# A change to a kernel

A Trainium2 kernel in Tile. Each change is traced through the code before it is run; then its result is given, and at the end why.

## The inputs

From the reference program:

~~~python
D_MODEL = 2048
BATCH = 1
SEQ = 512
DEPTH = 1
N_META = 16
CONV_W = D_MODEL // 2
N_CONV_GROUPS = 16
CONV_K = 3
RWKV_W = D_MODEL // 2
HEAD_N = 64
N_RWKV_HEADS = RWKV_W // HEAD_N
DECAY_LORA = 96
AAA_LORA = 96
GATE_LORA = 256
D_FF = 5632
FFN_K = 3
RMS_EPS = 1e-6
GN_EPS = 64e-5
DECAY_SCALE = math.exp(-0.5)
CONV_COLS = 3 * CONV_W
RWKV_COLS = 3 * RWKV_W + DECAY_LORA + AAA_LORA + GATE_LORA
IN_COLS = CONV_COLS + RWKV_COLS
kernel_name = "hymba_conv_rwkv7_hybrid_layer"
_drawn_inputs = setup_inputs
def setup_inputs(seed: int = 0) -> dict:
    key = jax.random.key(seed)
    ks = jax.random.split(key, 24)
    f32 = jnp.float32
    nrm = lambda k, shape, s: jax.random.normal(k, shape, f32) * s
    d = D_MODEL
    return {
        "x": nrm(ks[0], (BATCH, SEQ, d), 1.0),
        "meta_tokens": nrm(ks[1], (N_META, d), 1.0),
        "g_pre_mix": 1.0 + nrm(ks[2], (d,), 0.05),
        "w_in": nrm(ks[3], (d, IN_COLS), d ** -0.5),
        "conv_w": nrm(ks[4], (CONV_K, CONV_W), CONV_K ** -0.5),
        "mu_rwkv": jax.random.uniform(ks[5], (RWKV_COLS,), f32, 0.1, 0.9),
        "w_decay_up": nrm(ks[6], (DECAY_LORA, RWKV_W), 0.1 * DECAY_LORA ** -0.5),
        "w0": nrm(ks[7], (RWKV_W,), 0.5) - 0.5,
        "a_up": nrm(ks[8], (AAA_LORA, RWKV_W), 0.1 * AAA_LORA ** -0.5),
        "a0": nrm(ks[9], (RWKV_W,), 0.1),
        "g_up": nrm(ks[10], (GATE_LORA, RWKV_W), GATE_LORA ** -0.5),
        "k_k": 0.85 + nrm(ks[11], (RWKV_W,), 0.05),
        "k_a": 1.0 + nrm(ks[12], (RWKV_W,), 0.05),
        "r_k": nrm(ks[13], (N_RWKV_HEADS, HEAD_N), 0.1),
        "ln_x_w": 1.0 + nrm(ks[14], (RWKV_W,), 0.05),
        "ln_x_b": nrm(ks[15], (RWKV_W,), 0.02),
        "w_out": nrm(ks[16], (CONV_W + RWKV_W, d), (CONV_W + RWKV_W) ** -0.5),
        "g_post_mix": 1.0 + nrm(ks[17], (d,), 0.05),
        "g_pre_ffn": 1.0 + nrm(ks[18], (d,), 0.05),
        "w_gate_up": nrm(ks[19], (d, 2 * D_FF), d ** -0.5),
        "conv_ffn": nrm(ks[20], (FFN_K, D_FF), FFN_K ** -0.5),
        "w_down": nrm(ks[21], (D_FF, d), D_FF ** -0.5),
        "g_post_ffn": 1.0 + nrm(ks[22], (d,), 0.05),
    }
def setup_inputs(seed=0):
    import zlib
    import numpy as np
    out = dict(_drawn_inputs(seed))
    spreads = {}
    factors = {'w_decay_up': 8.0,
     'a_up': 3.415,
     'a0': 2.672,
     'k_k': 8.0,
     'ln_x_w': 3.116,
     'ln_x_b': 7.673}
    for name, (base, spread) in spreads.items():
        noise = np.random.default_rng([zlib.crc32(name.encode()), seed]).standard_normal(out[name].shape)
        drawn = base * np.exp(spread * noise) if base else spread * noise
        out[name] = __import__('jax').numpy.asarray(drawn.astype(out[name].dtype))
    for name, factor in factors.items():
        out[name] = (out[name] * factor).astype(out[name].dtype)
    return out
~~~

## The kernel

This version passes the check below. Parts that the changes do not touch are left out, as marked.

~~~python
import math
import concourse.bass as bass
import concourse.tile as tile
from concourse import mybir
F32 = mybir.dt.float32
F32R = mybir.dt.float32r
AF = mybir.ActivationFunctionType
ALU = mybir.AluOpType
AX = mybir.AxisListType
PSUM = bass.MemoryType.PSUM
DRAM = bass.MemoryType.DRAM
D = 2048
SEQ = 512
META = 16
L = SEQ + META
KT = D // 128
CW = 1024
NP = 8
C = 32
NC = 17
LP = NC * C
T0 = META - 2
TY = L - T0
FF = 5632
NF = FF // 128
GF = 4
NG = NF // GF
EPS = 1e-6
GN_EPS = 64e-5
DS = math.exp(-0.5)
COLS = {}
NCOL = 0
for _n, _w in (("g_pre", KT), ("mu", 28), ("w0", NP), ("a0", NP), ("k_k", NP), ("k_a", NP), ("r_k", NP),
               ("lnw", NP), ("lnb", NP), ("conv_w", 3 * NP), ("g_post", KT), ("g_ffn", KT),
               ("conv_ffn", 3 * NF), ("g_post_ffn", KT)):
    COLS[_n] = NCOL
    NCOL += _w
T_WD, T_AD, T_GD, T_K, T_R, T_V, T_CC, T_CH, T_CB = 0, 1, 2, 4, 12, 20, 28, 36, 44
# ... lines 39 to 51 stand in the diff
    nc = tc.nc
    V, S, G, PE, SP = nc.vector, nc.scalar, nc.gpsimd, nc.tensor, nc.sync
    from contextlib import ExitStack
    ctx = ExitStack()
    cp = ctx.enter_context(tc.tile_pool(name="cp", bufs=1))
    ap = ctx.enter_context(tc.tile_pool(name="ap", bufs=1))
    wp = ctx.enter_context(tc.tile_pool(name="wp", bufs=2))
    mp = ctx.enter_context(tc.tile_pool(name="mp", bufs=2, space=PSUM))
# ... lines 60 to 81 stand in the diff
        V.tensor_tensor(out=lo, in0=raw, in1=hi.bitcast(F32), op=ALU.subtract)
        return hi, lo
    def gemm(src, mov, spans, first=None, into=None, kept=None, parts=1):
        for ku in range(KT // 4):
            if kept is not None:
                hi, lo = kept[ku]
            else:
                hi, lo = wload(src[ku], into and into[ku]) if ku or first is None else first
            for k4 in range(4):
                k = ku * 4 + k4
                ws = slice(k4 * 128, k4 * 128 + 128)
                xh, xl = mov[k]
                for pi, (w, x) in enumerate(((hi, xh), (hi, xl), (lo, xh))):
                    for o, a, b in spans:
                        PE.matmul(o, w[:, ws], x[:, a:b], start=(k == 0 and pi == 0),
                                  stop=(k == KT - 1 and pi == 2))
                    if pi == 2 or parts == 3:
                        yield
    def run(g):
        for _ in g:
            pass
    def split(x, hi, lo, scale=None):
        if scale is None:
            S.copy(hi, x)
            V.tensor_tensor(out=lo, in0=x, in1=hi.bitcast(F32), op=ALU.subtract)
        else:
            S.activation(out=hi, in_=x, func=AF.Copy, scale=scale)
            V.scalar_tensor_tensor(out=lo, in0=x, scalar=scale, in1=hi.bitcast(F32), op0=ALU.mult, op1=ALU.subtract)
    def a_tiles(k, n):
        hi = ap.tile([128, L], F32R, name=f"ahi{k}")
        lo = ap.tile([128, L], F32R, name=f"alo{k}")
        return hi[:, :n], lo[:, :n]
    def rsqrt_guess(m, r, q):
        S.activation(out=r, in_=m, func=AF.Abs_reciprocal_sqrt)
        S.activation(out=q, in_=r, func=AF.Square)
        V.tensor_tensor(out=q, in0=m, in1=q, op=ALU.mult)
    def rms(ss, r, m, q, psp, tag, pb=2):
        n = r.shape[-1]
        ps = psp.tile([128, 512], F32, name="psn", tag=tag, bufs=pb)[:, :n]
        for i, x in enumerate(ss):
            PE.matmul(ps, ones, x, start=(i == 0), stop=(i == len(ss) - 1))
        V.tensor_scalar(out=m, in0=ps, scalar1=1.0 / D, scalar2=EPS, op0=ALU.mult, op1=ALU.add)
        rsqrt_guess(m, r, q)
        V.tensor_scalar(out=q, in0=q, scalar1=-0.5, scalar2=1.5, op0=ALU.mult, op1=ALU.add)
        V.tensor_tensor(out=r, in0=r, in1=q, op=ALU.mult)
    HL = ((0, 264), (264, 528))
# ... lines 128 to 133 stand in the diff
            G.memset(t, 0.0)
            SUV.append(t)
        AT = p1.tile([128, 2, NC, C], F32, name="AT")
        xs = []
        ss = []
        for k in range(KT):
            xr = p1.tile([128, LP], F32, name="krv"[k % 3], bufs=2)[:, :L]
            SP.dma_start(xr, I["xT"][k])
            if k == 1:
                SP.dma_start(par[:, KT:], I["par"][:, KT:])
                V.tensor_scalar(out=omu[:, :28], in0=par[:, COLS["mu"]:COLS["mu"] + 28], scalar1=-1.0, scalar2=1.0,
                                op0=ALU.mult, op1=ALU.add)
# ... lines 146 to 152 stand in the diff
            split(xr, hi, lo, pc("g_pre", k))
            xs.append((hi, lo))
            sq = p1.tile([128, LP], F32, name=("sg", "al", "t1", "t2", "t3", "Pi")[k if k < 2 else 2 + k % 4])[:, :L]
            S.activation(out=sq, in_=xr, func=AF.Square)
            if k < 2:
                ss.append(sq)
            else:
                (G, V)[k % 2].tensor_tensor(out=ss[k % 2], in0=ss[k % 2], in1=sq, op=ALU.add)
        norm1 = []
        def inproj(t, halves, into=None):
            ps = mp.tile([128, 2, 512], F32, name="mps")
            yield from gemm(I["w_in"][t], xs, [(ps[:, i, :b - a], a, b) for i, (a, b) in enumerate(halves)],
                            first if t == 0 else None, into, None, 1 if t in (T_WD, T_AD) else PARTS)
            return ps
        def evac(ps, t0, o, halves):
            rstd = norm1[0]
            if halves[0][1] - halves[0][0] == halves[1][1] - halves[1][0]:
                n = halves[0][1] - halves[0][0]
                a = halves[0][0]
                V.tensor_tensor(out=o[:, a - t0:a - t0 + 2 * n].rearrange("p (a b) -> p a b", a=2),
                                in0=ps[:, :, :n], in1=rstd[:, a:a + 2 * n].rearrange("p (a b) -> p a b", a=2),
                                op=ALU.mult)
            else:
                for i, (a, b) in enumerate(halves):
                    V.tensor_tensor(out=o[:, a - t0:b - t0], in0=ps[:, i, :b - a], in1=rstd[:, a:b], op=ALU.mult)
        def shift(ps, mi, o):
# ... lines 179 to 181 left out
            G.memset(zm[:, 0:1], 0.0)
            S.activation(out=zm[:, 1:], in_=z, func=AF.Copy, scale=pc("mu", mi))
            V.scalar_tensor_tensor(out=o, in0=z, scalar=omu[:, mi:mi + 1], in1=zm[:, :L], op0=ALU.mult, op1=ALU.add)
        def shifted(t, o):
            shift((yield from inproj(t, HL)), t, o)
        blkr = p1.tile([128, 128], F32R, name="blkr")
        V.tensor_copy(blkr, blk)
        def parts(x, hi, lo):
            split(x[:, :L], hi[:, :L], lo[:, :L])
            return hi, lo
        def blocksum(x):
            for a, b in HL:
                yield a, b, auxmm([(blkr, x[0]), (blkr, x[1])], a, b)
        def rtile(name):
            return p1.tile([128, LP], F32R, name=name)
        def auxmm(terms, a, b):
            ps = aux.tile([128, 512], F32, name="aux")
            for i, (w, x) in enumerate(terms):
                PE.matmul(ps[:, :b - a], w, x[:, a:b], start=(i == 0), stop=(i == len(terms) - 1))
# ... lines 201 to 203 left out
        def lora_in(t):
            if t == T_WD:
                wad = p1.tile(xr_shape, F32R, name="XR", bufs=2).rearrange("p a b c d -> p (a b c d)")
                wd, ad = inproj(t, HL), inproj(T_AD, HL, [
                    (wad[:, 1024 * i:1024 * i + 512], wad[:, 1024 * i + 512:1024 * i + 1024]) for i in range(KT // 4)])
                for _ in range(KT):
                    next(wd)
                    yield
                    if _ >= LAG:
                        next(ad)
                        yield
                for _ in range(max(0, LAG - LATE)):
                    next(ad)
                    yield
                ps0 = yield from wd
                rstd = p1.tile([128, L], F32, name="rstd")
                m, q = p1.tile([128, LP], F32, name="t1"), p1.tile([128, LP], F32, name="t2")
                for a, b in HL:
                    rms([x[:, a:b] for x in ss], rstd[:, a:b], m[:, a:b], q[:, a:b], aux, "aux")
                norm1.append(rstd)
# ... lines 224 to 228 left out
                S.activation(out=o, in_=o, func=AF.Tanh)
                split(o, *lox[0])
                o = tb[:, L:2 * L]
                shift((yield from ad), T_AD, o)
                split(o, *lox[1])
            else:
                o = p1.tile([128, 2 * C * C + C], F32, name="tb")[:, :L]
                yield from shifted(t, o)
                S.activation(out=o, in_=o, func=AF.Sigmoid)
                split(o, *lox[2 + t - T_GD])
        lsp = [[dp.tile([128, L], F32, name=f"l{n}{P}") for n in range(4)] for P in range(NP)]
        def lora(P, n):
# ... lines 241 to 243 left out
            raw, hi, lo = p1.tile([128, 256], F32, name="lr")[:, :m], w[:, :m], w[:, 512:512 + m]
            SP.dma_start(raw, I["lora"][P, :, 128 * n:128 * n + m])
            split(raw, hi, lo)
            terms = []
            for k in range(m // 128):
                x, ws = lox[n + k], slice(128 * k, 128 * k + 128)
                terms += [(hi[:, ws], x[0]), (hi[:, ws], x[1]), (lo[:, ws], x[0])]
            o = p1.tile([128, L], F32, name="lo")
            for a, b in HL:
                ps = auxmm(terms, a, b)
                if n < 2:
                    S.activation(out=o[:, a:b], in_=ps, func=AF.Sigmoid, bias=pc(("w0", "a0")[n], P))
# ... lines 256 to 268 left out
        def prep(P):
# ... lines 270 to 291 left out
            t1 = p1.tile([128, LP], F32, name="t1")
# ... lines 293 to 297 left out
            x = parts(t1, rtile("t3"), rtile("t2"))
            yield 0, PD1
            t2 = p1.tile([128, LP], F32, name="t2")
            for a, b, ps in blocksum(x):
                V.tensor_scalar(out=t2[:, a:b], in0=ps, scalar1=1e-24, scalar2=None, op0=ALU.max)
            t3 = p1.tile([128, LP], F32, name="t3")
# ... lines 304 to 318 left out
            br = p1.tile([128, LP], F32, name="t3")
            V.scalar_tensor_tensor(out=br[:, :L], in0=r[:, :L], scalar=pc("r_k", P), in1=k[:, :L], op0=ALU.mult, op1=ALU.mult)
            x = parts(br, rtile("t1"), rtile("t2"))
# ... lines 322 to 376 left out
        def inverse(s):
# ... lines 378 to 383 left out
            H = C // 2
            tb = p1.tile([128, 2 * C * C + C], F32, name="tb")[:NQ]
            bb, tt = tb[:, :C * C + C], tb[:, C * C:]
# ... lines 387 to 483 left out
        def head_norm(P, tags):
            def room(i, dtype=F32):
                return p1.tile([128, L if tags[i] == "lo" else LP], dtype, name=tags[i])
# ... lines 487 to 502 left out
            t1 = room(1)
# ... lines 504 to 506 left out
            t2 = room(2)
# ... lines 508 to 510 left out
            t3 = room(3)
# ... lines 512 to 515 left out
                bv = p1.tile([128, L], F32, name="lo")
# ... lines 517 to 519 left out
                g = p1.tile([128, L], F32, name="lo")
# ... lines 521 to 523 left out
            else:
                o = p1.tile([128, LP], F32, name="k", bufs=2)[:, T0:L]
                V.scalar_tensor_tensor(out=o, in0=yc[:, T0:], scalar=pc("lnb", P), in1=g[:, T0:], op0=ALU.add,
# ... lines 527 to 530 left out
        def conv(j):
            zc = p1.tile([128, TY + 2], F32, name="zm")
            evac((yield from inproj(T_CC + j, HC)), T0 - 2, zc, HC)
            zh = p1.tile([128, TY + 2], F32, name="z", bufs=2)
            evac((yield from inproj(T_CH + j, HC)), T0 - 2, zh, HC)
            G.tensor_tensor(out=zc, in0=zc, in1=zh, op=ALU.mult)
            HB = ((T0, T0 + 258), (T0 + 258, L))
            ps = yield from inproj(T_CB + j, HB)
            u = p1.tile([128, TY], F32, name="lo")
            S.activation(out=u, in_=zc[:, 0:TY], func=AF.Copy, scale=pc("conv_w", j))
            for i in (1, 2):
                V.scalar_tensor_tensor(out=u, in0=zc[:, i:i + TY], scalar=pc("conv_w", i * NP + j), in1=u,
                                       op0=ALU.mult, op1=ALU.add)
            zb = p1.tile([128, TY], F32, name="z", bufs=2)
            evac(ps, T0, zb, HB)
            G.tensor_tensor(out=u, in0=u, in1=zb, op=ALU.mult)
            if j < NP - 1:
                SP.dma_start(ysp[j], u)
# ... lines 549 to 553 left out
        def task(name, gen, after, rank):
            tasks.append([rank, name, gen, after, 0.0])
        loras = [("lora", i, n) for i in range(NP) for n in range(3)]
        for P in range(NP):
# ... lines 558 to 563 left out
            if p:
                task(("inv", s), inverse(s), [("prep", P)], 0)
                task(("ahead", s), ahead(s), [("inv", s)] + (loras if s == 0 else [("half", s - 1)]), 0)
# ... lines 567 to 569 left out
                else:
                    task(("last", 0), head_norm(P - 1, ("sg", "t1", "t2", "t3")), [("scan", s)], 2)
                    task(("last", 1), head_norm(P, ("al", "kk", "Pi", "lo")), [("scan", s)], 2)
# ... lines 573 to 579 left out
        held = None
        while tasks or any(fills) or cur:
# ... lines 582 to 585 left out
            if go:
# ... lines 587 to 591 left out
                try:
                    with tc.high_priority(offset=0 if new and t[1][0] in ("ahead", "scan") else HP):
                        cost, delay = next(t[2])
                    if t[1][0] == "scan" and ("half", t[1][1]) in st:
                        done["half", t[1][1]] = now
# ... lines 597 to 606 left out
            if cur is None:
                for q in fills:
                    if q and all(a in done for a in q[0][2]):
                        cur = q.pop(0)
                        break
            if cur is None:
                now = max(now + 0.1, min(t[4] for t in ready))
                continue
            try:
                next(cur[1])
                now += FC if cur[0][0] == "lorain" and cur[0][1] == 0 else FC / PARTS
            except StopIteration:
                done[cur[0]] = now + PO
                cur = None
        ys = []
        for i, k in enumerate(KORD):
            if k in ylast:
                yr = ylast[k]
            else:
                yr = p1.tile([128, LP], F32, name="rv"[i % 2], bufs=2)[:, :TY]
                SP.dma_start(yr, ysp[k])
# ... lines 628 to 692 stand in the diff
                mixed(ps, m, 0)
                last.append((ps, keep))
            n = 0
            res = iter(())
            for m, (ps, keep) in zip(range(KT - 3, KT), last):
                for _ in gemm(None, ys, half(ps, 1), kept=keep):
# ... lines 699 to 813 stand in the diff
    r = {}
    x = np.concatenate([A["meta_tokens"], A["x"][0]], axis=0)
    r["xT"] = x.T.reshape(KT, 128, L)
    def tiles(w):
        k, n = w.shape
        return w.reshape(k // 512, 4, 128, n // 128, 128).transpose(3, 0, 2, 1, 4).reshape(n // 128, k // 512, 128, 512)
    w = A["w_in"]
    o = 3 * CW
    def pad(a, n):
        return np.concatenate([a, np.zeros(a.shape[:-1] + (n - a.shape[-1],), a.dtype)], axis=-1)
    o3 = o + 3 * CW
    cols = [pad(w[:, o3:o3 + 96], 128), pad(w[:, o3 + 96:o3 + 192], 128), w[:, o3 + 192:o3 + 448],
            w[:, o + CW:o + 2 * CW], w[:, o:o + CW], w[:, o + 2 * CW:o + 3 * CW],
# ... lines 827 to 835 stand in the diff
    gup = A["g_up"].reshape(2, 128, NP, 128).transpose(2, 1, 0, 3).reshape(NP, 128, 256)
    r["lora"] = np.concatenate([up(A["w_decay_up"]), up(A["a_up"]), gup], axis=2)
    def col(v):
        return v.reshape(-1, 128).T
    mu = A["mu_rwkv"]
    mo = 3 * CW
    mus = [pad(mu[mo:mo + 96], 128), pad(mu[mo + 96:mo + 192], 128), mu[mo + 192:],
           mu[CW:2 * CW], mu[:CW], mu[2 * CW:3 * CW]]
    r["par"] = np.concatenate([col(v) for v in (
        A["g_pre_mix"], np.concatenate(mus), A["w0"], A["a0"], A["k_k"], A["k_a"], A["r_k"].reshape(-1), A["ln_x_w"],
        A["ln_x_b"], A["conv_w"].reshape(-1), A["g_post_mix"], A["g_pre_ffn"], A["conv_ffn"].reshape(-1),
        A["g_post_ffn"])], axis=1)
    f = np.float32
    pi = np.arange(128)[:, None]
    s = pi % 32
    t = np.arange(32)[None, :]
    isk = (pi // 32) % 2 == 0
    gm = np.concatenate([((s < t) & isk), s <= t], axis=1)
    am = s < t
    blk = (pi // 64) == (np.arange(128)[None, :] // 64)
    sm = np.broadcast_to((np.arange(LP) % C != 0)[None, :], (128, LP))
    r["cst"] = np.concatenate([np.ones((128, 128)), blk, gm, am, sm], axis=1).astype(f)
    return {k: np.ascontiguousarray(v) for k, v in r.items()}
def kernel(**inputs):
    import numpy as np
    import concourse.bacc as bacc
    from concourse.bass_utils import run_bass_kernel_spmd
    arrays = layout(np, inputs)
    nc = bacc.Bacc("TRN2", target_bir_lowering=False, num_devices=1, dynamic_dma_scratch_size=1024)
    I = {k: nc.dram_tensor(k + "_dram", v.shape, mybir.dt.from_np(v.dtype), kind="ExternalInput").ap()
         for k, v in arrays.items()}
    out = nc.dram_tensor("out_dram", (KT, 128, SEQ), F32, kind="ExternalOutput").ap()
    with tile.TileContext(nc, schedule_with_timeline_sim=True) as tc:
        hymba(tc, I, out)
    r = run_bass_kernel_spmd(nc, [{k + "_dram": v for k, v in arrays.items()}], core_ids=[0])
    got = np.asarray(r.results[0]["out_dram"])
    return np.ascontiguousarray(got.reshape(D, SEQ).T)[None]
~~~

## The check

Each version is built for the chip and then run in the instruction-level simulator with its race detector on. The run must end, and the outputs must be finite and agree with the reference within bounds. A version can fail by a data race, a semaphore race, a deadlock, NaN or inf, wrong values, a read of memory that it has not written, or a refusal by the build. The simulator fills memory that was never written with NaN and refuses most reads of bytes that still belong to an earlier tile. Tile gives a tile its slot at its first write; tiles of one tag take their slots in the order in which the code first writes them, while other ready work may be reordered; a deadlock over slots is found when the kernel is built.

## Change 1, to the kernel above

~~~diff
--- before.py
+++ after.py
@@ -39,13 +39,15 @@
 NT_IN = 52
 KORD = (0, 1, 2, 3, 4, 5, 6, 8, 9, 10, 11, 12, 13, 14, 15, 7)
 HP = 2000
+HW = 264
 D1, D2, D3, F3 = 1.8, 1.92, 2.05, 0.8
 NS, NSE, NDE, ND, SD = 3.0, 3.42, 8.0, 8.15, 19.28
 PD1, PD2, PD3 = 4.69, 14.27, 1.82
 ID, LD, PO, FC = 37.04, 4.5, 7.0, 0.68
 LAG, LATE = 7, 6
 PARTS = 3
-N1, N2, N5 = 9, 5, 20
+N1, N2 = 9, 5
+N5 = 20
 N4 = 2
 GSUMS = ((0, 4, 8), (0, 2, 4, 8, 10))
 def hymba(tc, I, out, ysp=None):
@@ -60,22 +62,17 @@
     dp = ctx.enter_context(tc.tile_pool(name="dp", bufs=1, space=DRAM))
     par = cp.tile([128, NCOL], F32, name="par")
     SP.dma_start(par[:, :KT], I["par"][:, :KT])
-    cst = cp.tile([128, 256 + 64 + 32 + LP], F32, name="cst")
+    ones = cp.tile([128, 128], F32, name="ones")
     z0 = cp.tile([128, 1], F32, name="z0")
     V.memset(z0, 0.0)
     S.activation(out=z0, in_=z0, func=AF.Copy, scale=1.0)
-    ones = cst[:, 0:128]
-    blk = cst[:, 128:256]
-    gmask = cst[:, 256:320]
-    amask = cst[:, 320:352]
-    smask = cst[:, 352:352 + LP]
     omu = cp.tile([128, 28 + NP], F32, name="omu")
     def pc(n, i):
         return par[:, COLS[n] + i:COLS[n] + i + 1]
     if ysp is None:
         ysp = dp.tile([KT, 128, TY], F32, name="ysp")
     def wload(src, into=None):
-        raw = wp.tile([128, 512], F32, name="raw", bufs=3)
+        raw = wp.tile([128, 2 * HW], F32, name="raw", bufs=3)[:, :512]
         SP.dma_start(raw, src)
         hi, lo = into or (wp.tile([128, 512], F32R, name="whi", bufs=3), wp.tile([128, 512], F32R, name="wlo", bufs=3))
         S.copy(hi, raw)
@@ -128,6 +125,11 @@
     HY = ((0, 258), (258, TY))
     with tc.tile_pool(name="p1", bufs=1) as p1, tc.tile_pool(name="aux", bufs=2, space=PSUM) as aux, \
             tc.tile_pool(name="st", bufs=2, space=PSUM) as stp, tc.manual_schedule(engines={mybir.EngineType.PE}):
+        cst = p1.tile([128, 128 + 64 + 32 + LP], F32, name="cst")
+        blk = cst[:, 0:128]
+        gmask = cst[:, 128:192]
+        amask = cst[:, 192:224]
+        smask = cst[:, 224:224 + LP]
         SUV = []
         for i in range(3):
             t = p1.tile([128, 2, 2, 64], F32, name=f"SUV{i}")
@@ -146,7 +148,8 @@
                 V.tensor_scalar(out=omu[:, 28:], in0=par[:, COLS["k_a"]:COLS["k_a"] + NP], scalar1=-1.0, scalar2=1.0,
                                 op0=ALU.mult, op1=ALU.add)
             if k == 2:
-                SP.dma_start(cst, I["cst"])
+                SP.dma_start(ones, I["cst"][:, :128])
+                SP.dma_start(cst, I["cst"][:, 128:])
             if k == 0:
                 first = wload(I["w_in"][0][0])
             hi, lo = a_tiles(k, L)
@@ -628,65 +631,72 @@
             hi, lo = a_tiles(i, TY)
             split(yr, hi, lo)
             ys.append((hi, lo))
-    with tc.tile_pool(name="p2", bufs=2) as p2, tc.tile_pool(name="ps2", bufs=1, space=PSUM) as ps2:
-        h = p2.tile([128, KT, TY], F32, name="h", bufs=1)
-        def squares(ss, x, m, n_last=1):
-            n = x.shape[-1]
-            sq = ss if m == 0 else p2.tile([128, TY], F32, name="sq")[:, :n]
-            S.activation(out=sq, in_=x, func=AF.Square)
-            if 0 < m < KT - n_last:
-                G.tensor_tensor(out=ss, in0=ss, in1=sq, op=ALU.add)
-            return sq
-        def halves(name):
-            return [p2.tile([128, b - a], F32, name=f"{name}{i}", bufs=1) for i, (a, b) in enumerate(HY)]
-        def rms2(ss, r, tag="d"):
+    with tc.tile_pool(name="p2", bufs=1) as p2, tc.tile_pool(name="ps2", bufs=1, space=PSUM) as ps2:
+        WB = {"R": 5, "H": 2, "O": 3}
+        h = p2.tile([128, KT, TY], F32, name="acc", bufs=1)
+        hsp = dp.tile([KT, 128, SEQ], F32, name="hsp")
+        def small(n=HW, dtype=F32):
+            return p2.tile([128, HW], dtype, name="q", bufs=8)[:, :n]
+        def wide(name="raw"):
+            if name == "raw":
+                return wp.tile([128, 2 * HW], F32, name="raw", bufs=3)
+            return p2.tile([128, 2 * HW], F32, name=name, bufs=1)
+        def big(tag, dtype=F32R):
+            return p2.tile([128, 1024], dtype, name=tag, bufs=WB[tag])
+        def rms2(ss, r):
             n = r.shape[-1]
-            m, q = (p2.tile([128, TY], F32, name="ta")[:, :n] for _ in range(2))
-            rms(ss, r, m, q, ps2, tag)
-        ss, r1, ss2, r2 = halves("ss"), halves("ra"), halves("sb"), halves("rb")
-        hs = [a_tiles(m, TY) for m in range(KT)]
+            rms(ss, r, small(n), small(n), ps2, "d")
+        def by_half(t):
+            return [t[:, i * HW:i * HW + b - a] for i, (a, b) in enumerate(HY)]
+        ss, r1 = by_half(wide("hxh")), by_half(wide("hxl"))
+        hs = [a_tiles(m, 2 * HW) for m in range(KT)]
+        WIN = ((0, 258), (256, TY))
         sq = [None, None]
         def mixed(ps, m, i):
             a, b = HY[i]
-            sq[i] = squares(ss[i], ps[i][:, :b - a], m)
-            S.activation(out=h[:, m, a:b], in_=ps[i][:, :b - a], func=AF.Copy, scale=pc("g_post", m))
-        def residual(i):
+            x = ps[i][:, :b - a]
+            sq[i] = ss[i] if m == 0 else small(b - a)
+            S.activation(out=sq[i], in_=x, func=AF.Square)
+            if 0 < m < KT - 1:
+                G.tensor_tensor(out=ss[i], in0=ss[i], in1=sq[i], op=ALU.add)
+            S.activation(out=h[:, m, a:b], in_=x, func=AF.Copy, scale=pc("g_post", m))
+        def wait_t4(tt, m):
+            return tt[:, 2, m, 0], tt[:, 2, m, 1]
+        def residual(i, tt):
             a, b = HY[i]
+            c, d = WIN[i]
             for m in range(KT):
-                xr = p2.tile([128, 264], F32, name="xr", bufs=12)[:, :b - a]
+                xr = small(b - a)
                 SP.dma_start(xr, I["xT"][m, :, T0 + a:T0 + b])
-                hm = p2.tile([128, 264], F32, name="xr", bufs=12)[:, :b - a]
+                hm = small(b - a)
                 V.tensor_tensor(out=hm, in0=h[:, m, a:b], in1=r1[i], op=ALU.mult)
                 G.tensor_tensor(out=h[:, m, a:b], in0=hm, in1=xr, op=ALU.add)
-                split(h[:, m, a:b], hs[m][0][:, a:b], hs[m][1][:, a:b], pc("g_ffn", m))
+                hi, lo = act(tt, m, i)
+                split(h[:, m, c:d], hi, lo, pc("g_ffn", m))
+                if i:
+                    SP.dma_start(hsp[m], h[:, m, 2:])
                 yield
+        def act(tt, m, i):
+            if i and m < KT // 2:
+                return [x[:, :258] for x in wait_t4(tt, m)]
+            return [x[:, i * HW:i * HW + 258] for x in hs[m]]
         def half(ps, i):
             a, b = HY[i]
             return [(ps[i][:, :b - a], a, b)]
-        def ups():
-            t = mp.tile([128, 2, 512], F32, name="mps")
-            return [t[:, i] for i in range(2)], ps2.tile([128, 512], F32, name="u", bufs=2)
-        def kept_weights():
-            return [(p2.tile([128, SEQ], F32R, name="hhi", bufs=8), p2.tile([128, SEQ], F32R, name="hlo", bufs=8))
-                    for _ in range(KT // 4)]
-        def products(f, ps, pu):
-            yield from gemm(I["w_gate"][f], hs, [half(ps, i)[0] for i in range(2)])
-            yield from gemm(I["w_up"][f], hs, [(pu, 2, TY)])
         for m in range(KT - 3):
             t = mp.tile([128, 2, 512], F32, name="mps")
             ps = [t[:, i] for i in range(2)]
             run(gemm(I["w_out"][m], ys, [half(ps, i)[0] for i in range(2)]))
             for i in range(2):
                 mixed(ps, m, i)
-        acc = p2.tile([128, KT, SEQ], F32R, name="acc", bufs=1)
+        kw = p2.tile([128, 3, 4, 2, 512], F32R, name="tt", bufs=1)
         with tc.manual_schedule(engines={mybir.EngineType.PE}):
             last = []
-            for m in range(KT - 3, KT):
-                if m == KT - 3:
-                    keep = kept_weights()
+            for n, m in enumerate(range(KT - 3, KT)):
+                keep = [(kw[:, n, ku, 0], kw[:, n, ku, 1]) for ku in range(KT // 4)]
+                if n == 0:
                     ps = [ps2.tile([128, 512], F32, name="u", bufs=2) for _ in range(2)]
                 else:
-                    keep = [tuple(acc[:, ((m - KT + 2) * 4 + ku) * 2 + j] for j in range(2)) for ku in range(KT // 4)]
                     t = mp.tile([128, 2, 512], F32, name="mps")
                     ps = [t[:, i] for i in range(2)]
                 run(gemm(I["w_out"][m], ys, half(ps, 0), into=keep))
@@ -699,115 +709,271 @@
                     n += 1
                     if n == N1:
                         rms2([ss[0], sq[0]], r1[0])
-                        res = residual(0)
+                        res = residual(0, None)
                     if n % 2 == 0:
                         next(res, None)
                 mixed(ps, m, 1)
             run(res)
-            f0 = ups()
-            keep = [kept_weights() for _ in range(2)]
+            tt = p2.tile([128, 3, KT // 2, 2, 260], F32R, name="tt", bufs=1)
+            rb = wide("rb")
+            rw = [rb[:, i * HW:i * HW + 258] for i in range(2)]
+            def load(src):
+                raw = big("R", F32)
+                SP.dma_start(raw, src)
+                return raw
+            def parted(raw, hi=None, lo=None):
+                hi, lo = hi or [big("H")], lo or [big("O")]
+                n = 1024 // len(hi)
+                for i, x in enumerate(hi):
+                    S.copy(x, raw[:, i * n:i * n + n])
+                n = 1024 // len(lo)
+                for i, x in enumerate(lo):
+                    hn = len(hi) * n // 1024
+                    hp = hi[0][:, i * n:i * n + n] if len(hi) == 1 else hi[i]
+                    V.tensor_tensor(out=x, in0=raw[:, i * n:i * n + n], in1=hp.bitcast(F32), op=ALU.subtract)
+                def at(parts, c):
+                    n = 1024 // len(parts)
+                    return parts[c // n][:, c % n:c % n + 128]
+                return lambda c: at(hi, c), lambda c: at(lo, c)
+            def standard(outs, w, m0, x, first, last):
+                for j in range(KT // 2):
+                    for pi, (p, q) in enumerate(((0, 0), (0, 1), (1, 0))):
+                        for o, i, c in outs:
+                            PE.matmul(o, w[p](128 * j), x(m0 + j, i)[q][:, c:258], start=(first and j == 0 and pi == 0),
+                                      stop=(last and j == KT // 2 - 1 and pi == 2))
+                    yield
+            def x_of(m, i):
+                return act(tt, m, i)
+            t = mp.tile([128, 2, 512], F32, name="mps")
+            u0 = ps2.tile([128, 512], F32, name="u", bufs=2)
+            f0 = [t[:, i, :258] for i in range(2)], [u0[:, i * 256:i * 256 + 256] for i in range(2)]
+            ws = []
+            for b in range(4):
+                raw = load(I["w_gu"][0, b])
+                two = lambda n: [wp.tile([128, 512], F32R, name=n, bufs=3) for _ in range(2)]
+                hi = None if b < 2 else [big("R")] if b == 2 else two("whi")
+                lo = None if b < 3 else two("wlo")
+                ws.append(parted(raw, hi, lo))
             res = iter(())
-            for i, ((a, b), (c, d)) in enumerate(zip(HY, ((2, 258), (258, TY)))):
-                gg = gemm(I["w_gate"][0], hs, half(f0[0], i), **{("into", "kept")[i]: keep[0]})
-                gu = gemm(I["w_up"][0], hs, [(f0[1][:, c - 2:d - 2], c, d)], **{("into", "kept")[i]: keep[1]})
-                for n, _ in enumerate(zip(gg, gu)):
-                    if i == 0 and n == N2:
-                        rms2([ss[1], sq[1]], r1[1])
-                        res = residual(1)
-                    next(res, None)
-                run(gu)
+            n = 0
+            for i in range(2):
+                for b in range(4):
+                    o = (f0[b // 2][i], i, 2 * (b // 2))
+                    for _ in standard([o], ws[b], KT // 2 * (b % 2), x_of, b % 2 == 0, b % 2 == 1):
+                        if i == 0 and n == N2:
+                            rms2([ss[1], sq[1]], r1[1])
+                            res = residual(1, tt)
+                        n += 1
+                        next(res, None)
                 run(res)
-            f1 = ups()
-            for n, _ in enumerate(products(1, *f1)):
-                for i, (a, b) in enumerate(HY):
+            H = KT // 2
+            def sums():
+                for j in range(H):
+                    g0, g1 = pc("g_ffn", j), pc("g_ffn", H + j)
+                    w = [slice(c, d) for c, d in WIN]
+                    b11 = small(258)
+                    S.activation(out=b11, in_=h[:, j, w[0]], func=AF.Copy, scale=g0)
+                    t1 = small(258)
+                    V.scalar_tensor_tensor(out=t1, in0=h[:, j, w[1]], scalar=g0, in1=b11, op0=ALU.mult,
+                                           op1=ALU.subtract)
+                    split(t1, *[x[:, HW:HW + 258] for x in hs[j]])
+                    yield
+                    t2 = small(258)
+                    V.scalar_tensor_tensor(out=t2, in0=h[:, H + j, w[1]], scalar=g1, in1=t1, op0=ALU.mult,
+                                           op1=ALU.subtract)
+                    split(t2, *[tt[:, 0, j, p, :258] for p in range(2)])
+                    yield
+                    t3 = small(258)
+                    G.tensor_tensor(out=t3, in0=t2, in1=b11, op=ALU.subtract)
+                    split(t3, *[tt[:, 1, j, p, :258] for p in range(2)])
+                    yield
+            def last_sum():
+                for j in range(H):
+                    t2 = small(258)
+                    V.tensor_tensor(out=t2, in0=tt[:, 0, j, 0, :258].bitcast(F32), in1=tt[:, 0, j, 1, :258].bitcast(F32),
+                                    op=ALU.add)
+                    t4 = small(258)
+                    V.scalar_tensor_tensor(out=t4, in0=h[:, H + j, 0:258], scalar=pc("g_ffn", H + j), in1=t2,
+                                           op0=ALU.mult, op1=ALU.subtract)
+                    split(t4, *[tt[:, 2, j, p, :258] for p in range(2)])
+            t = mp.tile([128, 2, 512], F32, name="mps")
+            f1 = [t[:, i, :258] for i in range(2)], [ps2.tile([128, 512], F32, name=n, bufs=2)[:, :256] for n in "ud"]
+            sb = [wide() for _ in range(2)]
+            n = 0
+            su = sums()
+            for b in range(4):
+                w = parted(load(I["w_gu"][1, b]))
+                outs = [(f1[b // 2][i], i, 2 * (b // 2)) for i in range(2)]
+                for _ in standard(outs, w, KT // 2 * (b % 2), x_of, b % 2 == 0, b % 2 == 1):
                     if n < KT:
-                        sq[i] = squares(ss2[i], h[:, n, a:b], n)
+                        for i, (c, d) in enumerate(HY):
+                            acc_, e = sb[n % 2], (G, V)[n % 2]
+                            x = acc_[:, c:d] if n < 2 else small(d - c)
+                            S.activation(out=x, in_=h[:, n, c:d], func=AF.Square)
+                            if n > 1:
+                                e.tensor_tensor(out=acc_[:, c:d], in0=acc_[:, c:d], in1=x, op=ALU.add)
                     if n == N5:
-                        rms2([ss2[i], sq[i]], r2[i])
-        hid = {}
-        def gateup(f):
-            ps, pu = f0 if f == 0 else f1 if f == 1 else ups()
-            if f > 1:
-                run(products(f, ps, pu))
-            zg = p2.tile([128, TY], F32, name="ta")
-            for i, (a, b) in enumerate(HY):
-                V.tensor_tensor(out=zg[:, a:b], in0=ps[i][:, :b - a], in1=r2[i], op=ALU.mult)
-            u = p2.tile([128, SEQ], F32, name="sq")
-            S.activation(out=u, in_=zg[:, 0:SEQ], func=AF.Copy, scale=pc("conv_ffn", f))
-            for i in (1, 2):
-                V.scalar_tensor_tensor(out=u, in0=zg[:, i:i + SEQ], scalar=pc("conv_ffn", i * NF + f), in1=u,
-                                       op0=ALU.mult, op1=ALU.add)
-            S.activation(out=u, in_=u, func=AF.Silu)
-            for i, (a, b) in enumerate(((2, 258), (258, TY))):
-                G.tensor_tensor(out=u[:, a - 2:b - 2], in0=u[:, a - 2:b - 2], in1=r2[i][:, 2 - 2 * i:], op=ALU.mult)
-            V.tensor_tensor(out=u, in0=u, in1=pu, op=ALU.mult)
-            hi = p2.tile([128, SEQ], F32R, name="hhi", bufs=8)
-            lo = p2.tile([128, SEQ], F32R, name="hlo", bufs=8)
-            split(u, hi, lo)
-            hid[f] = (hi, lo)
-        acc = p2.tile([128, KT, SEQ], F32, name="acc", bufs=1)
-        def down(g, a, b, after, keep=None, kept=None):
-            for m in range(KT):
-                hi, lo = kept[m] if kept else wload(I["w_down"][g, m], keep and keep[m])
-                pd = ps2.tile([128, 512], F32, name="u" if b - a < SEQ and m % 2 else "d", bufs=2)[:, :b - a]
-                for i in range(GF):
-                    xh, xl = hid[g * GF + i]
-                    ws = slice(i * 128, i * 128 + 128)
-                    for pi, (w, x) in enumerate(((hi, xh), (hi, xl), (lo, xh))):
-                        PE.matmul(pd, w[:, ws], x[:, a:b], start=(i == 0 and pi == 0), stop=(i == GF - 1 and pi == 2))
-                if g == 0:
-                    S.copy(acc[:, m, a:b], pd)
+                        for i, (c, d) in enumerate(HY):
+                            rms2([x[:, c:d] for x in sb], rb[:, i * HW + 2 * i:i * HW + 2 * i + d - c])
+                        V.tensor_copy(rb[:, HW:HW + 2], rb[:, 256:258])
+                    n += 1
+                    next(su, None)
+            hid = {}
+            def gated(f, zg, ups):
+                z3 = zg.rearrange("p (i t) -> p i t", i=2)
+                r3 = rb.rearrange("p (i t) -> p i t", i=2)
+                G.tensor_tensor(out=z3[:, :, :258], in0=z3[:, :, :258], in1=r3[:, :, :258], op=ALU.mult)
+                u = wide()
+                u3 = u[:, :SEQ].rearrange("p (i t) -> p i t", i=2)
+                S.activation(out=u3, in_=z3[:, :, 0:256], func=AF.Copy, scale=pc("conv_ffn", f))
+                for i in (1, 2):
+                    V.scalar_tensor_tensor(out=u3, in0=z3[:, :, i:i + 256], scalar=pc("conv_ffn", i * NF + f), in1=u3,
+                                           op0=ALU.mult, op1=ALU.add)
+                S.activation(out=u[:, :SEQ], in_=u[:, :SEQ], func=AF.Silu)
+                G.tensor_tensor(out=u3, in0=u3, in1=r3[:, :, 2:258], op=ALU.mult)
+                for i in range(2):
+                    V.tensor_tensor(out=u3[:, i], in0=u3[:, i], in1=ups[i], op=ALU.mult)
+                if f % GF < 3:
+                    hi, lo = (wp.tile([128, 512], F32R, name=n, bufs=3) for n in ("whi", "wlo"))
                 else:
-                    V.tensor_tensor(out=acc[:, m, a:b], in0=acc[:, m, a:b], in1=pd, op=ALU.add)
-                after(m)
-        for g in range(NG):
-            for i in range(GF):
-                gateup(g * GF + i)
-            if g:
-                down(g - 1, 0, SEQ, lambda m: None)
-        HS = SEQ // 2
-        keep = [a_tiles(m, SEQ) for m in range(KT)]
-        ss3, r3 = halves("ss"), halves("ra")
-        sqs = [None, None]
-        def square(i):
-            a, b = i * HS, i * HS + HS
-            def f(m):
-                if i == 0 and m == 2:
-                    V.tensor_scalar(out=z0, in0=acc[:, 0, 0:1], scalar1=0.0, scalar2=1.0, op0=ALU.mult, op1=ALU.add)
-                    S.activation(out=z0, in_=z0, func=AF.Abs_reciprocal_sqrt)
-                if m == 0:
-                    sqs[i] = [ss3[i][:, :HS]]
-                x = squares(ss3[i][:, :HS], acc[:, m, a:b], m, 1 + i)
-                if m >= KT - 1 - i:
-                    sqs[i].append(x)
-                S.activation(out=acc[:, m, a:b], in_=acc[:, m, a:b], func=AF.Copy, scale=pc("g_post_ffn", m))
-            return f
-        def finish(i, m, n):
-            a, b = i * HS, i * HS + HS
-            o = acc[:, m:m + n, a:b]
-            V.tensor_tensor(out=o, in0=o, in1=r3[i][:, :HS].unsqueeze(1).to_broadcast([128, n, HS]), op=ALU.mult)
-            e = G if m in GSUMS[i] else V
-            e.tensor_tensor(out=o, in0=o, in1=h[:, m:m + n, 2 + a:2 + b], op=ALU.add)
-        def store(i, m, n):
-            a, b = i * HS, i * HS + HS
-            SP.dma_start(out[m:m + n, :, a:b].rearrange("m p t -> p m t"), acc[:, m:m + n, a:b])
-        with tc.manual_schedule(engines={mybir.EngineType.PE}):
-            down(NG - 1, 0, HS, square(0), keep=keep)
-        with tc.manual_schedule(engines={mybir.EngineType.PE, mybir.EngineType.DVE}):
-            second = square(1)
-            def after(m):
-                second(m)
-                if m == N4:
-                    rms2(sqs[0], r3[0][:, :HS], "u")
-                if N4 < m <= N4 + 8:
-                    finish(0, 2 * (m - N4 - 1), 2)
-                    if (m - N4) % 2 == 0:
-                        store(0, 2 * (m - N4 - 2), 4)
-            down(NG - 1, HS, SEQ, after, kept=keep)
-            rms2(sqs[1], r3[1][:, :HS], "u")
-            for m in range(0, KT, 2):
-                finish(1, m, 2)
-                store(1, m, 2)
+                    hi, lo = (p2.tile([128, 2 * HW], F32R, name=n, bufs=1)[:, :SEQ] for n in ("hxh", "hxl"))
+                split(u[:, :SEQ], hi, lo)
+                hid[f] = (hi, lo)
+            def plain(f, ps, pu):
+                zg = wide()
+                for i in range(2):
+                    S.copy(zg[:, i * HW:i * HW + 258], ps[i])
+                gated(f, zg, pu)
+            plain(0, *f0)
+            plain(1, *f1)
+            last_sum()
+            X11 = [[x[:, :258] for x in hs[j]] for j in range(H)]
+            X21 = [[x[:, :258] for x in hs[H + j]] for j in range(H)]
+            X22 = [[x[:, HW:HW + 258] for x in hs[H + j]] for j in range(H)]
+            X1 = [[x[:, HW:HW + 258] for x in hs[j]] for j in range(H)]
+            X2, X3, X4 = ([[tt[:, n, j, p, :258] for p in range(2)] for j in range(H)] for n in range(3))
+            def seven(f):
+                a21, a22, a11, a12 = (load(I["w_gu"][f, b]) for b in (2, 3, 0, 1))
+                s1, s2, s4 = (big("R", F32) for _ in range(3))
+                V.tensor_tensor(out=s1, in0=a21, in1=a22, op=ALU.add)
+                V.tensor_tensor(out=s2, in0=s1, in1=a11, op=ALU.subtract)
+                s3 = a21
+                G.tensor_tensor(out=s3, in0=a11, in1=a21, op=ALU.subtract)
+                V.tensor_tensor(out=s4, in0=a12, in1=s2, op=ALU.subtract)
+                t = mp.tile([128, 2, 512], F32, name="mps")
+                x, y = t[:, 0, :258], t[:, 1, :258]
+                z = ps2.tile([128, 512], F32, name="u", bufs=2)[:, :258]
+                zg = wide()
+                def product(o, raw, b, first):
+                    hi, lo = parted(raw)
+                    for j in range(H):
+                        for q in range(2):
+                            PE.matmul(o, hi(128 * j), b[j][q], start=(first and j == 0 and q == 0), stop=False)
+                    for j in range(H):
+                        PE.matmul(o, lo(128 * j), b[j][0], start=False, stop=j == H - 1)
+                def kept(o):
+                    c = small(258)
+                    S.copy(c, o)
+                    return c
+                product(x, a11, X11, True)
+                m1 = kept(x)
+                product(y, s1, X1, True)
+                m5 = kept(y)
+                product(x, s2, X2, False)
+                u2 = kept(x)
+                product(y, s4, X22, False)
+                V.tensor_tensor(out=zg[:, HW:HW + 258], in0=u2, in1=y, op=ALU.add)
+                product(x, s3, X3, False)
+                c22 = small(258)
+                V.tensor_tensor(out=c22, in0=m5, in1=x, op=ALU.add)
+                product(z, a12, X21, True)
+                V.tensor_tensor(out=zg[:, :258], in0=m1, in1=z, op=ALU.add)
+                product(x, a22, X4, False)
+                gated(f, zg, (x[:, 2:], c22[:, 2:]))
+            acc = p2.tile([128, KT, SEQ], F32, name="acc", bufs=1)
+            def down(g, a, b, after, ws):
+                for m in range(KT):
+                    if m % 2 == 0:
+                        w = ws(m // 2)
+                    pd = ps2.tile([128, 512], F32, name="u" if b - a < SEQ and m % 2 else "d", bufs=2)[:, :b - a]
+                    for i in range(GF):
+                        xs_ = hid[g * GF + i]
+                        for pi, (p, q) in enumerate(((0, 0), (0, 1), (1, 0))):
+                            PE.matmul(pd, w[p](512 * (m % 2) + 128 * i), xs_[q][:, a:b], start=(i == 0 and pi == 0),
+                                      stop=(i == GF - 1 and pi == 2))
+                    if g == 0:
+                        S.copy(acc[:, m, a:b], pd)
+                    else:
+                        V.tensor_tensor(out=acc[:, m, a:b], in0=acc[:, m, a:b], in1=pd, op=ALU.add)
+                    after(m)
+            for f in range(2, NF):
+                seven(f)
+                if f % GF == 0:
+                    g = f // GF - 1
+                    down(g, 0, SEQ, lambda m: None, lambda n: parted(load(I["w_down"][g, n])))
+            HS = SEQ // 2
+            wd = []
+            def last_w(n):
+                if n == len(wd):
+                    raw = load(I["w_down"][NG - 1, n])
+                    if n < 2:
+                        wd.append(parted(raw))
+                    else:
+                        two = [a_tiles(2 * n + i, SEQ) for i in range(2)]
+                        wd.append(parted(raw, *zip(*two)))
+                return wd[n]
+            halves = (HS, SEQ), (0, HS)
+            hl = p2.tile([128, KT, SEQ], F32, name="tt", bufs=1)
+            s3_, r3_ = wide("hxh"), wide()
+            ss3, r3 = ([t[:, i * HW:i * HW + HS] for i in range(2)] for t in (s3_, r3_))
+            sqs = [None, None]
+            def square(i):
+                a, b = halves[i]
+                def f(m):
+                    if i == 0 and m == 2:
+                        V.tensor_scalar(out=z0, in0=acc[:, 0, a:a + 1], scalar1=0.0, scalar2=1.0, op0=ALU.mult,
+                                        op1=ALU.add)
+                        S.activation(out=z0, in_=z0, func=AF.Abs_reciprocal_sqrt)
+                    if m == 0:
+                        sqs[i] = [ss3[i]]
+                    x = ss3[i] if m == 0 else small(HS)
+                    S.activation(out=x, in_=acc[:, m, a:b], func=AF.Square)
+                    if 0 < m < KT - 1 - i:
+                        G.tensor_tensor(out=ss3[i], in0=ss3[i], in1=x, op=ALU.add)
+                    if m >= KT - 1 - i:
+                        sqs[i].append(x)
+                    S.activation(out=acc[:, m, a:b], in_=acc[:, m, a:b], func=AF.Copy, scale=pc("g_post_ffn", m))
+                return f
+            def finish(i, m, n):
+                a, b = halves[i]
+                o = acc[:, m:m + n, a:b]
+                V.tensor_tensor(out=o, in0=o, in1=r3[i].unsqueeze(1).to_broadcast([128, n, HS]), op=ALU.mult)
+                e = G if m in GSUMS[i] else V
+                e.tensor_tensor(out=o, in0=o, in1=hl[:, m:m + n, a:b], op=ALU.add)
+            def store(i, m, n):
+                a, b = halves[i]
+                SP.dma_start(out[m:m + n, :, a:b].rearrange("m p t -> p m t"), acc[:, m:m + n, a:b])
+            def rms3(i):
+                n = HS
+                rms(sqs[i], r3[i], small(n), small(n), ps2, "u")
+            down(NG - 1, *halves[0], square(0), last_w)
+            for m in range(0, KT, 4):
+                SP.dma_start(hl[:, m:m + 4], hsp[m:m + 4].rearrange("m p t -> p m t"))
+            with tc.manual_schedule(engines={mybir.EngineType.DVE}):
+                second = square(1)
+                def after(m):
+                    second(m)
+                    if m == N4:
+                        rms3(0)
+                    if N4 < m <= N4 + 8:
+                        finish(0, 2 * (m - N4 - 1), 2)
+                        if (m - N4) % 2 == 0:
+                            store(0, 2 * (m - N4 - 2), 4)
+                down(NG - 1, *halves[1], after, last_w)
+                rms3(1)
+                for m in range(0, KT, 2):
+                    finish(1, m, 2)
+                    store(1, m, 2)
     ctx.close()
 def layout(np, inp):
     A = {k: np.asarray(v) for k, v in inp.items()}
@@ -827,9 +993,9 @@
             w[:, CW:2 * CW], w[:, 2 * CW:3 * CW], w[:, :CW]]
     r["w_in"] = tiles(np.concatenate(cols, axis=1))
     r["w_out"] = tiles(A["w_out"].reshape(KT, 128, D)[list(KORD)].reshape(D, D))
-    r["w_gate"] = tiles(A["w_gate_up"][:, :FF])
-    r["w_up"] = tiles(A["w_gate_up"][:, FF:])
-    r["w_down"] = A["w_down"].reshape(NG, GF, 128, KT, 128).transpose(0, 3, 2, 1, 4).reshape(NG, KT, 128, 512)
+    r["w_gu"] = A["w_gate_up"].reshape(2, KT // 2, 128, 2, NF, 128).transpose(4, 3, 0, 2, 1, 5).reshape(NF, 4, 128, 1024)
+    r["w_down"] = A["w_down"].reshape(NG, GF, 128, KT // 2, 2, 128).transpose(0, 3, 2, 4, 1, 5).reshape(
+        NG, KT // 2, 128, 1024)
     def up(w):
         w = w.reshape(-1, NP, 128).transpose(1, 0, 2)
         return np.concatenate([w, np.zeros((NP, 128 - w.shape[1], 128), w.dtype)], axis=1)
~~~

### Trace

1. The hunks in order.
 - Constants: `HW = 264` is new; N1, N2, N5 keep their values.
 - Top: `ones` becomes its own `cp` tile of 128 columns, `cst` moves out, and `raw` in `wp` widens from 512 to 528 words, bufs 3.
 - `p1`: `cst` is now a `p1` tile without the first 128 columns, and two DMAs replace one.
 - `p2` head: pool tags "acc", "q" (8), "R" (5), "H" (2), "O" (3), "hxh", "hxl", "rb", "tt"; DRAM tile `hsp`; windows `WIN`.
 - w_out tail: kept weights `kw` in tag "tt".
 - Main part: `standard` for f=0 and 1, `sums`, `last_sum`, then `seven` for f=2..43, with `down` interleaved and a new ending.
 - `layout`: `w_gu` as (44, 4, 128, 1024) and `w_down` as (11, 8, 128, 1024).

2. `cst` slices: the array holds ones 128, blk 128, gm 64, am 32, sm 544. The DMA from column 128 fills 768 columns, and the tile is 128+64+32+544 = 768. `blk` is 0:128, `gmask` 128:192, `amask` 192:224, `smask` 224:768. The first printed uses (`blkr`, `rms`) follow the k=2 DMAs. Consistent.

3. `w_gu`: the reshape axes are (K half, k tile, row, gate/up, f, column), and the transpose gives f, gate/up, K half, row, k tile, column. Block b is 2*(gate/up)+(K half), so 0 and 1 are gate and 2 and 3 are up. `seven` unpacks (2, 3, 0, 1) as a21, a22, a11, a12. Correct.

4. Is the algebra right? T1=B12-B11, T2=B22-T1, and t3=t2-b11=B22-B12. `last_sum` stores B21-T2. Bank x collects A11·B11, then S2·T2, then S3·T3, then A22·(B21-T2), which is C21. Bank y has S1·T1 plus S4·B22, and with `u2` it gives C12. `c22` is m5 plus x before the last product, which is C22. z plus m1 is C11. The signs close.

5. PSUM. Bufs 2 of "mps" use 4 banks, "u" 2 and "d" 2, so 8 in all. In `seven`, x and y lie in different banks of t. Only the first product in each has start set; later ones add on set bits, as the Trainium skill's PSUM page states for a matmul without `first_mm`. In f0, `u0` holds two halves of one bank. The start for i=1 comes after the i=0 group is complete and clears bits, not data. No lost sum.

6. Windows. TY is 528-14 = 514, WIN is (0,258) and (256,514), each 258 wide. `rb` gets columns 0..257 and 266..521, then 264..265 copied from 256..257. `r3[:, :, :258]` is then fully written. For i=1, m<8 the activations go to `tt[:, 2, m]` and are read there by f0 and f1; `last_sum` overwrites them after those matmuls. `hs[j][264:522]` is free for T1. No unwritten bytes.

7. Space in p2, in bytes. acc is 16·514·4 = 32896; tt is 3·8·2·260·4 = 49920; R, H and O are 10·4096 = 40960; q is 8·1056 = 8448; hxh, hxl and rb are 6336. The sum is 138560. ap is 32·2112 = 67584. wp is 3·2112 + 6·2048 = 18624. cp is 1216+512+32+160 = 1920. The total is 226688, against about 228,200 with the kernel's own scratch argument. It fits by about 1,500. The p1 total cannot be formed from the printed lines; the visible growth there is 192 bytes.

8. f0 weights. Tag R takes load 0, load 1, load 2, the hi of b=2, then load 3: five, with raws 0 and 1 freed by their splits. H holds two, O three (b=0,1,2), and b=3 uses two `whi` and two `wlo` of three. f1 can load behind them, since raws are short-lived and the b=2 hi is freed when f0 ends. No cycle.

9. hid slots. `f % GF < 3` puts hid 0, 1, 2 in the three `whi`/`wlo` slots and hid 3 in hxh/hxl. gated(4) comes in code before down(0), so does its split block PE? The PE order is seven(4), then down(0), and down(0) needs nothing from hid 4. The PSUM operand `ups` is read before the split. Only `u` waits, in one of three "raw" slots. That suspicion fails.

10. R slots in `seven(2)`. `a21, a22, a11, a12 = (load(...)...)` is four first writes of tag R. `V.tensor_tensor(out=s1, in0=a21, in1=a22, op=ALU.add)` is the fifth, and WB["R"] is 5. The earlier R tiles of f0 and f1 can all be gone, so these five get slots. Next comes `V.tensor_tensor(out=s2, in0=s1, in1=a11, op=ALU.subtract)`, a sixth first write. Which of the five can be released before it?
 - s1 and a11: both are inputs of that very instruction.
 - a12: read by `V.tensor_tensor(out=s4, in0=a12, in1=s2, op=ALU.subtract)`, which needs s2.
 - a21: reused as s3; its last reader is `product(x, s3, X3, False)`.
 - a22: its last reader is `product(x, a22, X4, False)`.

11. Could the a21 or a22 product run ahead and free its slot? `product` calls `parted(raw)`, which takes an H and an O tile. The code order of H first writes is a11, s1, s2, s4, s3, a12, a22. The H tile for s3 or a22 is written only after the one for s2, which reads s2. PE is also in manual order, since this block is still inside `tc.manual_schedule(engines={mybir.EngineType.PE})`. The early release is excluded.

12. Does s3 in place help? `s3 = a21` adds no tile but keeps that slot live. A sixth slot would let s4 follow once a11 is split and subtracted; with five, s2 never starts. The wait is closed: s2 needs a slot, and every holder's last read lies at or behind s2. It holds on every schedule and for every f from 2.

13. The ending, briefly. `last_w` for n≥2 uses a_tiles 4..15, free after seven(43). `hl` takes tag "tt" after the last X4 read and is loaded from `hsp`, whose rows were stored in residual(1). Halves are swapped consistently in `finish` and `store`. No further fault appears.

14. Weighing: the algebra, windows, banks and layouts agree, and space in p2 fits narrowly. The slot cycle on tag R in `seven(2)` is certain and should be found while the kernel is built, before any value is computed. The remaining doubt is the unformed p1 total and the thin p2 margin, which would be a refusal instead. The forecast is a deadlock over slots.

Verdict before the run: it deadlocks (chance of passing: 4 in 100).

### Result

The version deadlocked.

~~~text
DeadlockException: Deadlock detected!
Tile tt_27342 (needed by I-27704, InstDMACopy from kernel.py::961) is waiting for a slot of tag 'tt' (without tag= or offset=, a tile's tag is its name) of pool 'p2' (bufs=1); all of that tag's slots are held by tt_13780.
Tile R_14677 (needed by I-14680, InstTensorTensor from kernel.py::859) is waiting for a slot of tag 'R' (without tag= or offset=, a tile's tag is its name) of pool 'p2' (bufs=5); all of that tag's slots are held by R_14668, R_14670, R_14672, R_14674, R_14676.
If the tiles on a line above must be live at the same time, raise bufs= for their tag or give some of them another tag.
  line 1034, in kernel: with tile.TileContext(nc, schedule_with_timeline_sim=True) as tc:
~~~

## Trying a fix

Steps 10 to 12 found it: `R_14677` is `s2`, line 859, behind five held R slots; `tt_27342` is `hl`, waiting downstream. Splitting `a11`, then `s1`, frees slots for a later `a12` and `s4`. Likewise `s3_` requests "hxh" while `hid[43]` still holds it; "raw" has room.

~~~diff
--- before.py
+++ after.py
@@ -854,11 +854,10 @@
             X2, X3, X4 = ([[tt[:, n, j, p, :258] for p in range(2)] for j in range(H)] for n in range(3))
             def seven(f):
-                a21, a22, a11, a12 = (load(I["w_gu"][f, b]) for b in (2, 3, 0, 1))
-                s1, s2, s4 = (big("R", F32) for _ in range(3))
+                a21, a22, a11 = (load(I["w_gu"][f, b]) for b in (2, 3, 0))
+                s1, s2 = (big("R", F32) for _ in range(2))
                 V.tensor_tensor(out=s1, in0=a21, in1=a22, op=ALU.add)
                 V.tensor_tensor(out=s2, in0=s1, in1=a11, op=ALU.subtract)
                 s3 = a21
                 G.tensor_tensor(out=s3, in0=a11, in1=a21, op=ALU.subtract)
-                V.tensor_tensor(out=s4, in0=a12, in1=s2, op=ALU.subtract)
                 t = mp.tile([128, 2, 512], F32, name="mps")
                 x, y = t[:, 0, :258], t[:, 1, :258]
@@ -878,6 +877,9 @@
                 product(x, a11, X11, True)
                 m1 = kept(x)
+                a12 = load(I["w_gu"][f, 1])
                 product(y, s1, X1, True)
                 m5 = kept(y)
+                s4 = big("R", F32)
+                V.tensor_tensor(out=s4, in0=a12, in1=s2, op=ALU.subtract)
                 product(x, s2, X2, False)
                 u2 = kept(x)
@@ -925,5 +927,5 @@
             halves = (HS, SEQ), (0, HS)
             hl = p2.tile([128, KT, SEQ], F32, name="tt", bufs=1)
-            s3_, r3_ = wide("hxh"), wide()
+            s3_, r3_ = wide(), wide()
             ss3, r3 = ([t[:, i * HW:i * HW + HS] for i in range(2)] for t in (s3_, r3_))
             sqs = [None, None]
~~~

The first five R tiles are `a21`, `a22`, `a11`, `s1`, `s2`; `a12` follows the split of `a11`, and `s4` that of `s1`, so five slots suffice and no byte is added. At the end `s3_` and `r3_` fit the three "raw" slots once `zg` and `u` of f = 43 are spent; under "hxh" the second half's `rms3(0)` would have blocked the matmuls that free `hid[43]`. Remaining risks are accuracy, the nested manual schedule and any further hidden fault. Chance of passing: 80 in 100.

The patched version stopped with an error in the simulator.

~~~text
RuntimeError: I-14750: start=False matmul into mps_14679 outside an open accumulation group in that PSUM bank (none started, already stopped, or the data belongs to another group): missing start=True?
~~~

### A second try, on top of the first

The run shows that the first fault is gone: the build finished, and a second fault that it hid now shows. I-14750 is a `start=False` matmul into `mps_14679`, the tile `t` of `seven`. Counted from there, it is likely the first of `product(x, s2, X2, False)`. Every `product` ends with `stop=j == H - 1`, so the group that `product(x, a11, X11, True)` opened is closed before `s2` adds to it. The `s4`, `s3` and `a22` products repeat the slip. A repair can keep a group open, or open one for each product. `x` is read between its products, so holding it open means reads of an unfinished group; one closed group per product, with the sums formed on VectorE, avoids those. The seven products and their operands stay.

~~~diff
--- before.py
+++ after.py
@@ -864,9 +864,9 @@
                 z = ps2.tile([128, 512], F32, name="u", bufs=2)[:, :258]
                 zg = wide()
-                def product(o, raw, b, first):
+                def product(o, raw, b):
                     hi, lo = parted(raw)
                     for j in range(H):
                         for q in range(2):
-                            PE.matmul(o, hi(128 * j), b[j][q], start=(first and j == 0 and q == 0), stop=False)
+                            PE.matmul(o, hi(128 * j), b[j][q], start=(j == 0 and q == 0), stop=False)
                     for j in range(H):
                         PE.matmul(o, lo(128 * j), b[j][0], start=False, stop=j == H - 1)
@@ -875,22 +875,28 @@
                     S.copy(c, o)
                     return c
-                product(x, a11, X11, True)
+                def plus(p, q):
+                    c = small(258)
+                    V.tensor_tensor(out=c, in0=p, in1=q, op=ALU.add)
+                    return c
+                product(x, a11, X11)
                 m1 = kept(x)
                 a12 = load(I["w_gu"][f, 1])
-                product(y, s1, X1, True)
+                product(y, s1, X1)
                 m5 = kept(y)
                 s4 = big("R", F32)
                 V.tensor_tensor(out=s4, in0=a12, in1=s2, op=ALU.subtract)
-                product(x, s2, X2, False)
-                u2 = kept(x)
-                product(y, s4, X22, False)
-                V.tensor_tensor(out=zg[:, HW:HW + 258], in0=u2, in1=y, op=ALU.add)
-                product(x, s3, X3, False)
-                c22 = small(258)
-                V.tensor_tensor(out=c22, in0=m5, in1=x, op=ALU.add)
-                product(z, a12, X21, True)
+                product(x, s2, X2)
+                u2 = plus(m1, x)
+                u5 = plus(u2, m5)
+                product(y, s4, X22)
+                V.tensor_tensor(out=zg[:, HW:HW + 258], in0=u5, in1=y, op=ALU.add)
+                product(x, s3, X3)
+                u3 = plus(u2, x)
+                c22 = plus(m5, u3)
+                product(z, a12, X21)
                 V.tensor_tensor(out=zg[:, :258], in0=m1, in1=z, op=ALU.add)
-                product(x, a22, X4, False)
-                gated(f, zg, (x[:, 2:], c22[:, 2:]))
+                product(x, a22, X4)
+                c21 = plus(u3, x)
+                gated(f, zg, (c21[:, 2:], c22[:, 2:]))
             acc = p2.tile([128, KT, SEQ], F32, name="acc", bufs=1)
             def down(g, a, b, after, ws):
~~~

Each product now starts and stops its own group, and each bank is read before the next start, which Tile orders. The sums are unchanged: `u5` plus `y`, `m5` plus `u3`, `u3` plus the last product, `m1` plus `z`. At most seven "q" tiles, `m1`, `m5`, `u2`, `u5`, `u3`, `c22` and `c21`, are live at once against eight slots, and no space is added. The ending has not yet been simulated, so accuracy or a further hidden fault remains possible. Chance of passing: 82 in 100.

The patched version passed the check.

The run confirms that the patched version builds within five R slots and agrees with the reference; it was not run on a chip. The patch cures the slot cycle and the closed groups. It gives up the early load of `a12` and the sums in PSUM across products, for four more VectorE adds. "The sums are unchanged" holds only up to rounding, since each product is now rounded on its own. No run tested the `s3_` line alone.

## Why change 1 failed

Slots are granted per tag at first write, in code order, and freed after the last access: the builder's stated behaviour, borne out by the deadlock message. Before the change neither tag R nor `seven` existed.

The second fault has another rule: the simulator accepts a `start=False` matmul such as these only while a group is open in that bank, and `stop=True` closes it. Its error message states this. The Trainium skill's PSUM page says that the last-matmul flag has no observable effect on the chip, so there the later products would still have added on set bits. Before the change `gemm` protected its outputs, with one start and one stop over all K tiles.

On a chip. The build stops while the instructions are being ordered, so no program exists and nothing reaches a chip.

The trace in hindsight. Steps 10 to 12 decided it, with the true cause. Step 13 is false at "No further fault appears". `s3_ = wide("hxh")` wants the only `hxh` slot while `hid[43]`, stored there since 43 % 4 = 3, is read through both `down(NG - 1, ...)` calls. `rms3(0)` needs `ss3[0]` on PE, in manual order, after m=2 of the second call; the remaining matmuls must read `hid[43]` before the slot frees. This second slot cycle is read from the code and was never run: the first build stopped earlier, and the first try already moved `s3_`.

Step 5 weighed `start` and the bits but not `stop`. Its account of the chip's bits holds; the simulator still refused a matmul into a closed group, a fault that the deadlock had hidden. The recounted p2 and total sums stand. The deadlock alone did not settle the algebra. The pass bears out the layouts, the windows and the space, and the algebra as the patched version sums it.

To carry over. When a block gains temporaries in one tag, count the tiles live at each first write and name the last reader of every holder. Repeat this for single-slot tags reused near the kernel's end, whose old tile may still be read by later matmuls in fixed PE order. Where several products share a bank, follow `stop` as well as `start`.
